# A change to a kernel

A Trainium2 kernel in Tile. Each change is traced through the code before it is run; then its result is given, and at the end why.

## The inputs

From the reference program:

~~~python
D_MODEL = 2048
BATCH = 1
SEQ = 256
DEPTH = 1
GRID_W = 64
WIN_H = 8
WIN_W = 16
Q_BLOCK = 128
HEAD_DIM = 128
NA_WIDTH = D_MODEL // 2
NA_HEADS = NA_WIDTH // HEAD_DIM
SSM_WIDTH = D_MODEL // 4
SSM_CH = 16
SSM_GROUPS = SSM_WIDTH // SSM_CH
SSM_STATE = 64
MEM_WIDTH = D_MODEL // 4
MEM_HEADS = 4
MEM_HEAD_DIM = MEM_WIDTH // MEM_HEADS
N_MEM = 256
MIX_WIDTH = NA_WIDTH + SSM_WIDTH + MEM_WIDTH
IN_WIDTH = 3 * NA_WIDTH + SSM_WIDTH + MEM_WIDTH
D_FF = 4 * D_MODEL
EPS = 1e-6
DT_MIN = 1e-3
DT_MAX = 1e-1
LAM_RE_MAX = -1e-4
kernel_name = "hybrid_natten_s5_memory_block"
_first_inputs = setup_inputs
_narrow_inputs = setup_inputs
~~~

The reference program's inputs, by name, type and shape:

~~~text
x: float32 [1, 256, 2048]
mem: float32 [1, 256, 2048]
norm_mix_pre: float32 [1, 2048]
w_in: float32 [1, 2048, 4096]
na_rpb: float32 [1, 8, 15, 31]
ssm_lam_re: float32 [1, 2, 32, 64]
ssm_lam_im: float32 [1, 2, 32, 64]
ssm_log_dt: float32 [1, 2, 32]
ssm_b_re: float32 [1, 2, 32, 64, 16]
ssm_b_im: float32 [1, 2, 32, 64, 16]
ssm_c_re: float32 [1, 2, 32, 16, 64]
ssm_c_im: float32 [1, 2, 32, 16, 64]
ssm_d: float32 [1, 32, 16]
w_glu: float32 [1, 512, 512]
b_glu: float32 [1, 512]
mem_norm: float32 [1, 2048]
w_mem_kv: float32 [1, 2048, 1024]
out_norm_na: float32 [1, 1024]
out_norm_ssm: float32 [1, 512]
out_norm_mem: float32 [1, 512]
w_out: float32 [1, 2048, 2048]
norm_mix_post: float32 [1, 2048]
norm_mlp_pre: float32 [1, 2048]
w_ff1: float32 [1, 2048, 8192]
w_ff2: float32 [1, 8192, 2048]
norm_mlp_post: float32 [1, 2048]
~~~

## The kernel

This version passes the check below. Parts that the changes do not touch are left out, as marked.

~~~python
import math
from contextlib import ExitStack
import numpy as np
import concourse.bass as bass
import concourse.tile as tile
from concourse import mybir
from concourse._compat import with_exitstack
from concourse.masks import make_identity
F32 = mybir.dt.float32
F32R = mybir.dt.float32r
I32 = mybir.dt.int32
AF = mybir.ActivationFunctionType
ALU = mybir.AluOpType
AX = mybir.AxisListType
PSUM = bass.MemoryType.PSUM
S = 256
D = 2048
KT = D // 128
DFF = 4 * D
GRID_W = 64
WIN_H = 8
WIN_W = 16
NAH = 8
MEMH = 4
EPS = 1e-6
LAM_RE_MAX = -1e-4
NB = S // 4
LEV = 6
SCALE = 128 ** -0.5
MASKED = -3.0e38
CH = 8
G1 = 6
HALF = DFF // 2 // 128
LASTK = 12
MARGIN = 200.0
MARGIN1 = 1200.0
SH_V = 1e9
SH_G = 500.0
BACK_V, BACK_G, BACK_A, BACK_TREE = 2600.0, 4000.0, 3000.0, 1700.0
WARM0, WARM1 = 7, 10
SUM_LAG = 5000.0
LAM_BACK = 900.0
GLU_AT = 2
V_PRE, V_MEM, V_NA, V_SSM, V_MO, V_POST, V_MLP, V_BGLU, V_D, NV = 0, 16, 32, 40, 44, 48, 64, 80, 84, 88
def plan():
    p = []
    def k_outer(m, cols, rows=KT):
        for k in range(rows):
            p.extend((m, k, c) for c in cols)
    def out_outer(m, cols, ks):
        for c in cols:
            p.extend((m, k, c) for k in ks)
# ... lines 53 to 61 left out
    for ks in (range(12, 16), range(8), range(8, 12)):
        for o in range(4):
            if o == GLU_AT and len(ks) == 8:
                out_outer("w_glu", range(4), range(4))
            for k in ks:
# ... lines 67 to 79 left out
def stream(mats):
    p = plan()
    out = np.empty((len(p) // CH, 128, CH, 128), np.float32)
    flat = {n: w.reshape(w.shape[0] // 128, 128, w.shape[1] // 128, 128) for n, w in mats.items()}
    for i, (m, k, c) in enumerate(p):
        out[i // CH, :, i % CH, :] = flat[m][k, :, c, :]
    return out.reshape(len(p) // CH, 128, CH * 128)
@with_exitstack
def hybrid_kernel(ctx: ExitStack, tc: tile.TileContext, A: dict, out: bass.AP, dbg=None):
    nc = tc.nc
    ctx.enter_context(tc.manual_schedule())
    mult, add, sub = ALU.mult, ALU.add, ALU.subtract
    clk = dict(V=0.0, G=0.0, A=0.0, E=0.0)
    chain = [None, 0.0]
    def book(e, cost):
        t = max(clk[e], clk["E"])
        if chain[0] is not None and chain[0] != e:
            t = max(t, chain[1])
        clk[e] = t + cost
        if chain[0] is not None:
            chain[:] = [e, t + cost + MARGIN]
    class Engine:
        def __init__(self, e, raw):
            self.e, self.raw = e, raw
        def __getattr__(self, name):
            f = getattr(self.raw, name)
            e = self.e
            def call(o, *a, **kw):
# ... lines 108 to 110 left out
                if e == "E":
# ... lines 112 to 116 left out
                    else:
                        c = max(n, 128) * 1.69 * (0.31 if m == 32 else 1.0) if n > 4 else 110.0
                elif name == "tensor_reduce":
                    c = 80 + 1.04 * a[0].shape[1] * a[0].shape[2]
                elif e == "A":
                    c = (205 + 0.83 * n + (80 if isinstance(kw.get("scale"), bass.AP) or "bias" in kw else 0)
                         + (186 if "accum_out" in kw else 0))
                elif e == "V":
                    c = (72 if n > 64 else 140) + n * {"tensor_copy": 0.52, "reciprocal": 8.0, "tensor_tensor_scan": 1.04,
                                   "tensor_scalar": 0.76, "memset": 0.3}.get(name, 1.04)
                else:
                    c = 155 + n * {"tensor_scalar": 0.9, "memset": 0.0, "tensor_copy": 1.6}.get(name, 2.1)
                if e == "V" and n > 64 and name == "tensor_tensor" and any(
                        abs(x.ap[-1][0]) >= 4 for x in (o, a[0]) if x.ap[-1][1] > 1):
                    c += 0.9 * n
# ... lines 132 to 134 left out
    V, G, ACT, PE = (Engine(e, r) for e, r in zip("VGAE", (nc.vector, nc.gpsimd, nc.scalar, nc.tensor)))
    const = ctx.enter_context(tc.tile_pool(name="const", bufs=1))
    wpool = ctx.enter_context(tc.tile_pool(name="wpool", bufs=3))
    small = ctx.enter_context(tc.tile_pool(name="small", bufs=4))
    ps = ctx.enter_context(tc.tile_pool(name="ps", bufs=1, space=PSUM))
    def acc():
        return ps.tile([128, 512], F32, name="acc", tag="bank", bufs=6)
    def att():
        return ps.tile([128, 512], F32, name="att", tag="bank", bufs=6)
    def big():
        return ps.tile([128, 1024], F32, name="big", tag="big", bufs=1)
    def tt(eng, o, a, b, op):
        eng.tensor_tensor(o, a, b, op=op)
    def stt(o, a, s, b, op0, op1):
        V.scalar_tensor_tensor(o, a, s, b, op0=op0, op1=op1)
    def ts(o, a, s1, op0, s2=None, op1=None, eng=None):
        if op1 is None:
            (eng or V).tensor_scalar(o, a, s1, None, op0=op0)
        else:
            (eng or V).tensor_scalar(o, a, s1, s2, op0=op0, op1=op1)
    def act(o, i, f=AF.Copy, **kw):
        ACT.activation(o, i, f, **kw)
    def split_task(h, l, src, g):
        act(h, src, AF.Copy, scale=g)
        yield
        stt(l, src, g, h.bitcast(F32), mult, sub)
    def split(h, l, src, g):
        act(h, src, AF.Copy, scale=g)
        stt(l, src, g, h.bitcast(F32), mult, sub)
    BD2 = const.tile([128, 2, 6, 128], F32, name="BD2")
    V.memset(BD2.rearrange("p a b c -> p (a b c)"), 0.0)
    BD = BD2[:, 0]
    vecs = const.tile([128, NV], F32, name="vecs")
    nc.scalar.dma_start(vecs, A["vecs"])
    dummy = small.tile([128, 2], F32, name="dummy", bufs=1)
    act(dummy, BD[:, 0, 0:2], AF.Exp)
    lam = const.tile([128, 3, 32], F32, name="lam")
    nc.scalar.dma_start(lam, A["lam"])
    def keep_warm(p, n):
        for _ in range(n):
            PE.matmul(p[:, 0:128], BD[:, 0, :], BD[:, 1, :], start=True, stop=True, skip_group_check=True)
    keep_warm(acc(), WARM0)
    ident = const.tile([128, 128], F32, name="ident")
    make_identity(nc, ident)
    ones = const.tile([128, 2], F32, name="ones")
    G.memset(ones, 1.0)
    mhalf = const.tile([128, 2], F32, name="mhalf")
    G.memset(mhalf, -0.5)
    pmask = const.tile([128, 2], F32, name="pmask")
    V.tensor_reduce(pmask, ident.rearrange("p (a j c) -> p j a c", a=4, j=2), axis=AX.XY, op=add)
    def col(base, i=0):
        return vecs[:, base + i:base + i + 1]
    tasks = []
    BACK = dict(V=BACK_V, G=BACK_G, A=BACK_A, v=BACK_TREE)
    def spawn(gen, pri=1, uses="VA", after=None):
        i = sum(1 for t in tasks if t[0] <= pri)
        tasks.insert(i, [pri, gen, clk[after] + MARGIN + MARGIN1 if after else clk["E"], uses])
        return gen
    def live(gen):
        return any(t[1] is gen for t in tasks)
    def step(t):
        chain[:] = ["", clk["E"]]
        try:
            more = next(t[1])
            t[2] = clk["E"] if more or not chain[0] else chain[1] + (MARGIN1 if t[0] <= 1 else 0.0)
        except StopIteration:
            tasks[:] = [u for u in tasks if u is not t]
            more = False
        chain[0] = None
        return more
    def tick():
        for t in list(tasks):
            more = t[2] <= clk["E"]
            while more and all(clk[e.upper()] - clk["E"] < BACK[e] for e in t[3]):
                more = step(t)
    def drain(g):
        while live(g):
            me = next(t for t in tasks if t[1] is g)
            was = dict(clk)
            clk["E"] = max(clk["E"], me[2])
            step(me)
            if clk == was:
                for t in list(tasks):
                    if t is not me:
                        step(t)
                if clk == was:
                    clk["E"] += 500.0
    def after(ns):
        t = clk["E"] + ns
        while clk["E"] < t:
            yield
    def wait_for(g):
        while live(g):
            yield
    def done(e):
        t = clk[e] + MARGIN
        while clk["E"] < t:
            yield
    wsrc = A["w"]
    NCHUNK = wsrc.shape[0]
    AHEAD, PREF = 2, 3
# ... lines 236 to 246 left out
    def cuts(c):
        return [0, 256, 512, CH * 128] if c == 0 else [0, CH * 128]
    def w_dma(upto):
        while W.nd <= min(upto, NCHUNK - 1):
            c = W.nd
            for f in before_dma.pop(c, ()):
                f()
            W.raw[c] = wpool.tile([128, CH * 128], F32, name="wraw", tag="wraw", bufs=3)
            for a, b in zip(cuts(c), cuts(c)[1:]):
                nc.sync.dma_start(W.raw[c][:, a:b], wsrc[c][:, a:b])
            W.nd += 1
    def conv_high(c):
        w_dma(c)
        for f in before_conv.pop(c, ()):
            f()
        keep = LASTK // 2 if c >= NCHUNK - LASTK // 2 else 0
        W.con[c] = tuple((hold[0] if keep else wpool).tile([128, CH * 128], F32R, name=n, tag=n, bufs=keep or 3)
                         for n in ("wh", "wl"))
        if c:
            act(W.con[c][0], W.raw[c])
    def conv_low(c):
        h, l = W.con[c]
        r = W.raw.pop(c)
        for a, b in zip(cuts(c), cuts(c)[1:]):
            if c == 0:
                act(h[:, a:b], r[:, a:b])
            tt(V, l[:, a:b], r[:, a:b], h[:, a:b].bitcast(F32), sub)
        W.end[c] = max(clk["A"], clk["V"])
        w_dma(c + PREF)
    def w_conv(upto):
        while W.nv <= min(upto, NCHUNK - 1):
            conv_high(W.nv)
            conv_low(W.nv)
            W.nv += 1
# ... lines 281 to 296 left out
    def mm3(o, wh, wl, xh, xl, start, stop):
        PE.matmul(o, wh, xh, start=start, stop=False, skip_group_check=True)
        PE.matmul(o, wh, xl, start=False, stop=False, skip_group_check=True)
        PE.matmul(o, wl, xh, start=False, stop=stop, skip_group_check=True)
    def mm_tok(o, fh, fl, wh, wl, start, stop):
        PE.matmul(o, fh, wh, start=start, stop=False, skip_group_check=True)
        PE.matmul(o, fh, wl, start=False, stop=False, skip_group_check=True)
        PE.matmul(o, fl, wh, start=False, stop=stop, skip_group_check=True)
    def rms(srcs, inv, name, bank=att, bcast=True, root=None, copy=True):
        v = small.tile([128, 2], F32, name="rv", tag="rv")
# ... lines 307 to 316 left out
        r = const.tile([128, 2], F32, name="rs_" + name)
# ... lines 318 to 329 left out
        b = const.tile([128, 256], F32, name="rb_" + name, tag="rb", bufs=3)
# ... lines 331 to 333 left out
    def run(g):
        while True:
            try:
                next(g)
            except StopIteration as e:
                return e.value
    def rsqrt(r, v):
        h = small.tile([128, 2], I32, name="rh", tag="rh")
        y = small.tile([128, 2], F32, name="ry", tag="ry")
        t = small.tile([128, 2], F32, name="rt", tag="rt")
        ts(h, v.bitcast(I32), 1, ALU.logical_shift_right)
        ts(y.bitcast(I32), h, -1.0, mult, 1597463007.0, add)
        ts(v, v, 0.5, mult)
        for i in range(3):
            tt(V, t, y, y, mult)
            stt(t, t, 1.0 if i < 2 else -1.0, v, mult, mult)
            stt(r if i == 2 else y, t, -1.5 if i < 2 else 1.5, y, add, mult)
    def rsqrt_pool(r, v):
        n = v.shape[1]
        y = small.tile([128, 2], F32, name="ry", tag="ry")[:, 0:n]
        t = small.tile([128, 2], F32, name="rt", tag="rt")[:, 0:n]
        tt(G, y, v, mhalf[:, 0:n], ALU.pow)
        tt(V, t, y, y, mult)
        stt(t, t, -0.5, v, mult, mult)
        stt(r, t, 1.5, y, add, mult)
    A1 = ExitStack()
    A2 = ExitStack()
    a1 = A1.enter_context(tc.tile_pool(name="a1", bufs=1, side="left"))
    a2 = A2.enter_context(tc.tile_pool(name="a2", bufs=1, side="right"))
    xH = a1.tile([128, KT, 256], F32R, name="xH", tag="x16", bufs=2)
    xL = a1.tile([128, KT, 256], F32R, name="xL", tag="x16", bufs=2)
    xst, mst = {}, {}
    sums = {}
    def x_in(k0, k1):
        q = k0 // 8
        if q not in xst:
            xst[q] = a2.tile([128, 8, 256], F32, name="xst", tag="AB", bufs=2)
        nc.sync.dma_start(xst[q][:, k0 - 8 * q:k1 - 8 * q, :], A["xT"][:, k0:k1, :])
    def m_in(q):
        mst[q] = a1.tile([128, 4, 256], F32, name="mst", tag="xst", bufs=2)
        nc.sync.dma_start(mst[q], A["memT"][:, 4 * q:4 * q + 4, :])
    def sumsq(name, src, eng=None, **kw):
        if name not in sums:
            sums[name] = a1.tile([128, 256], F32, name="sum_" + name, tag="sums", bufs=2)
            act(sums[name], src, AF.Square, **kw)
            return
        q = a1.tile([128, 256], F32, name="sq", tag="sq", bufs=2)
        act(q, src, AF.Square, **kw)
        tt(G, sums[name], sums[name], q, add)
    def x_prep(k):
        src = xst[k // 8][:, k % 8, :]
        split(xH[:, k, :], xL[:, k, :], src, col(V_PRE, k))
    tokst, part = {}, {}
    TOK = D // 2
    def tok_in(name, i):
        tokst[name, i] = a1.tile([128, TOK], F32, name="tokst", tag="v", bufs=2)
        t, h = i // 2, i % 2
        nc.sync.dma_start(tokst[name, i], A[name][:, t, h * TOK:(h + 1) * TOK])
    def tok_sum(name, i):
        if name not in part:
            part[name] = small.tile([128, 2, 2], F32, name="part_" + name, bufs=1)
        t, h = i // 2, i % 2
        q = tokst.pop((name, i))
        act(q, q, AF.Square, accum_out=part[name][:, t, h:h + 1])
    memS = {}
    def m_prep(k):
        src = mst[k // 4][:, k % 4, :]
        m = a1.tile([128, 2, 256], F32R, name="memS", tag="asb", bufs=4)
        memS[k] = m
        split(m[:, 0, :], m[:, 1, :], src, col(V_MEM, k))
    def at(table, c, f, *a):
        table.setdefault(c, []).append(lambda: f(*a))
# ... lines 406 to 420 left out
    def t32(name):
        return const.tile([128, 32], F32, name=name)
    lr, th, lbr, lbi, cfr, cfi = (t32(n) for n in ("lr", "th", "lbr", "lbi", "cfr", "cfi"))
    pw = a2.tile([128, LEV, 3, 32], F32, name="pw")
    def s32(name):
        return small.tile([128, 32], F32, name=name, tag=name, bufs=1)
    def gs(eng, o, a, s1, op0, s2=None, op1=None):
        if s2 is None and eng is G:
            s2, op1 = 0.0, add
        lam_ops[eng.e].append(lambda: ts(o, a, s1, op0, s2, op1, eng=eng))
    def gt(eng, o, a, b, op):
        lam_ops[eng.e].append(lambda: tt(eng, o, a, b, op))
    def gst(eng, o, a, c, b, op0, op1):
        if eng is V:
            lam_ops["V"].append(lambda: stt(o, a, c, b, op0, op1))
        else:
            u = s32("u")
            gs(G, u, a, c, op0)
            gt(G, o, u, b, op1)
    def horner(eng, p, x, cs):
        gs(eng, p, x, cs[0], mult)
        for c in cs[1:]:
            gst(eng, p, p, c, x, add, mult)
    def nearest(eng, k, x, f):
        gs(eng, k, x, f, mult, 12582912.0, add)
        gs(eng, k, k, -12582912.0, add)
    def minus(eng, r, x, k, parts):
        for i, c in enumerate(parts):
            gst(eng, r, k, -c, x if i == 0 else r, mult, add)
    def exp32(o, x):
        t, n, r = s32("et"), s32("ek"), s32("er")
        ni = small.tile([128, 32], I32, name="eni", tag="eni", bufs=1)
        gs(V, o, x, 88.0, ALU.min, -87.0, ALU.max)
        nearest(V, n, o, 1.4426950408889634)
        minus(V, r, o, n, (0.693359375, -2.12194440054690583e-4))
        gs(V, ni, n, 127.0, add, 8388608.0, mult)
        horner(V, t, r, [1.0 / math.factorial(i) for i in range(7, 0, -1)])
        gst(V, o, t, 1.0, ni.bitcast(F32), add, mult)
    lam_ops = dict(V=[], G=[])
    def lam_list():
        LR, LI, LD = lam[:, 0, :], lam[:, 1, :], lam[:, 2, :]
# ... lines 462 to 521 left out
    def lam_task(e):
        if e == "V":
            lam_list()
        else:
            yield from until(lambda: den_done)
        for f in lam_ops[e]:
            f()
            while clk[e] > clk["E"] + LAM_BACK:
                yield
    W0, CC, XS = {}, {}, {}
    def bcd(x, u0, n, k):
        return x[:, 8 * u0:8 * (u0 + n)][:, None, :, None].to_broadcast([128, 2, 8 * n, k])
    uT = a2.tile([128, 4, 256], F32, name="uT")
    U4 = a2.tile([128, 16, NB], F32, name="U4")
    wx = a2.tile([128, 8, 4, 2, 16], F32, name="wx")
    V.memset(wx.rearrange("p n l j b -> p (n l j b)"), 0.0)
    loaded = {}
    def load_b(ut):
        W0[ut] = a2.tile([128, 2, 2, 4, 2, 16], F32, name="W0", tag="W0", bufs=2)
        raw = W0[ut].rearrange("p d c q j b -> p (d c q j b)")[:, 0:256]
        nc.sync.dma_start(raw, A["b"][:, ut])
        loaded[ut] = raw, clk["E"] + 6000.0
    def prep_b(ut):
        yield from until(lambda: ut in loaded and clk["E"] > loaded[ut][1])
        raw = loaded[ut][0]
        w = a2.tile([128, 2, 2, 4, 4, 16], F32, name="W", tag="W", bufs=1)
        par = a2.tile([128, 4, 2, 2, 4], F32, name="par", tag="par", bufs=1)
        for i, x in enumerate((cfr, cfi, lbr, lbi)):
            act(par[:, i], x[:, 8 * ut:8 * ut + 8].rearrange("p (d q) -> p d q", d=2)[:, :, None, :]
                .to_broadcast([128, 2, 2, 4]))
        yield from done("A")
        for l in range(4):
            o = w[:, :, :, :, l, :]
            src = (w[:, :, :, :, l - 1, :].rearrange("p d c q b -> p (d c q) b") if l
                   else raw.rearrange("p (n b) -> p n b", b=16))
            r_, i_ = (par[:, 2 * min(l, 1) + i].rearrange("p d c q -> p (d c q)")[:, :, None].to_broadcast([128, 16, 16])
                      for i in range(2))
            t = a2.tile([128, 2, 2, 4, 16], F32, name="pt", tag="pt", bufs=1)
            tt(V, t.rearrange("p d c q b -> p (d c q) b"), src, i_, mult)
            tt(V, o.rearrange("p d c q b -> p (d c q) b"), src, r_, mult)
            tt(V, o[:, :, 0], o[:, :, 0], t[:, :, 1], sub)
            tt(V, o[:, :, 1], o[:, :, 1], t[:, :, 0], add)
            yield True
        yield from done("V")
        act(W0[ut].rearrange("p d c q j b -> p (d c q) j b"),
            w[:, :, :, :, 0, :].rearrange("p d c q b -> p (d c q) b")[:, :, None, :].to_broadcast([128, 16, 2, 16]))
        w0_done.add(ut)
        if ut % 2 == 0:
            XS[ut // 2] = a2.tile([128, 2, 16, NB], F32, name="XS", tag="AB", bufs=2)
        for d in range(2):
            for j in range(2):
                h = slice(64 * j, 64 * j + 64)
                act(wx[h, :, ::-1 if d == 0 else 1, j, :], w[h, d].rearrange("p c q l b -> p (c q) l b"))
            yield
            wt = a2.tile([128, 2, 4, 128], F32, name="W1T", tag="W1T", bufs=2)
            for c in range(2):
                p = att()
                for q in range(4):
                    PE.transpose(p[:, q * 128:(q + 1) * 128], wx[:, 4 * c + q].rearrange("p l j b -> p (l j b)"), ident)
                act(wt[:, c].rearrange("p q m -> p (q m)"), p)
            spawn(incr(ut, d, wt, clk["A"] + MARGIN), 2, "A")
            yield
        yield from until(lambda: (ut, 1) in xs_part)
    def incr(ut, d, wt, t0):
        yield from until(lambda: ssm_done and clk["E"] > t0 and (d == 0 or (ut, 0) in xs_part))
        p = att()
        X = p.rearrange("p (c q m) -> p c q m", c=2, q=4)
        for c in range(2):
            for q in range(4):
                PE.matmul(X[:, c, q, :], wt[:, c, q, :], U4[:, 4 * ut + q, :], start=True, stop=True,
                          skip_group_check=True)
        c0 = 8 * (ut % 2) + 4 * d
        act(XS[ut // 2][:, :, c0:c0 + 4, ::-1 if d else 1], X)
        xs_part.add((ut, d))
        yield
    CCs = [a2.tile([128, 64, 32], F32, name="CC", tag=f"CC{i}") for i in range(2)]
    for t in CCs:
        G.memset(t.rearrange("p n b -> p (n b)"), 0.0)
    def prep_c(ut):
        cw = a2.tile([128, 4, 2, 8, 16], F32, name="Cw", tag="ps" if ut < 2 else "W", bufs=1)
# ... lines 602 to 605 left out
        for l in range(1, 4):
            C, L = cw[:, l - 1], cw[:, l]
            t = a2.tile([128, 2, 8, 16], F32, name="pt", tag="pt", bufs=1)
            tt(V, t, C, bcd(lbi, ut, 1, 16), mult)
            tt(V, L, C, bcd(lbr, ut, 1, 16), mult)
            tt(V, L[:, 0], L[:, 0], t[:, 1], add)
            tt(V, L[:, 1], L[:, 1], t[:, 0], sub)
            yield True
        yield from done("V")
        for j in range(2):
            h = slice(64 * j, 64 * j + 64)
            act(CCs[ut % 2][h, :, 16 * j:16 * j + 16], cw[h].rearrange("p l c q b -> p (l c q) b"))
        CC[ut] = CCs[ut % 2].rearrange("p (l c q) b -> p l c q b", l=4, c=2)
        yield
    def k0(ut):
        p = att()
        cc = CC[ut]
        for d in range(2):
            for q in range(4):
                for c in range(2):
                    PE.matmul(p[32 * q:32 * q + 32, 96 * d:96 * d + 96],
                              W0[ut][:, d, c, q].rearrange("p j b -> p (j b)"),
                              cc[:, 0:3, c, 4 * d + q, :], start=(c == 0), stop=(c == 1), skip_group_check=True,
                              tile_position=(0, 32 * q))
        BD = BD2[:, ut % 2]
        for q in range(4):
            r = slice(32 * q, 32 * q + 32)
            for j in range(2):
                act(BD[r, 0:6, 32 * q + 16 * j:32 * q + 16 * j + 16],
# ... lines 635 to 637 left out
    def tree(g):
        X = XS[g]
        cols = slice(16 * g, 16 * g + 16)
        for up, l in [(1, l) for l in range(LEV)] + [(0, l) for l in range(LEV - 2, -1, -1)]:
            h = 1 << l
            d0 = 2 * h - 1 if up else 3 * h - 1
            n = len(range(d0, NB, 2 * h))
            dst, src = X[:, :, :, d0::2 * h], X[:, :, :, d0 - h:NB - h:2 * h]
            t = a2.tile([128, 2, 16, NB // 2], F32, name="ps", tag="ps", bufs=1)[:, :, :, 0:n]
            tt(V, t, src[:, ::-1], pw[:, l, 0:2, cols][:, :, :, None].to_broadcast([128, 2, 16, n]), mult)
            yield True
            tt(V, dst, dst, t, add)
            yield True
            tt(V, t, src, pw[:, l, 2, cols][:, None, :, None].to_broadcast([128, 2, 16, n]), mult)
            yield True
            tt(V, dst, dst, t, add)
            yield True
        yield from done("V")
    yg = uT
    yHL = {}
    def ssm_out(ut):
        p = att()
        BD = BD2[:, ut % 2]
        for n, (m, i, k, o) in enumerate(((0, 0, 3, 0), (3, 1, 3, 1), (1, 0, 2, 1), (4, 2, 2, 1), (2, 0, 1, 2),
                                          (5, 3, 1, 1))):
            PE.matmul(p[:, o * NB:(o + k) * NB], BD[:, m, :], uT[:, ut, i * NB:(i + k) * NB], start=(n == 0),
                      stop=False, skip_group_check=True)
        H = XS[ut // 2]
        for i in range(4):
            for d in range(2):
                l = (i + 1) % 4 if d == 0 else (4 - i) % 4
                for c in range(2):
                    for q in range(4):
                        h = H[:, c, 8 * (ut % 2) + 4 * d + q, :]
                        if d == 0:
                            o0, h = (1, h[:, 0:NB - 1]) if l else (0, h)
                        else:
                            o0, h = (0, h[:, NB - 2::-1]) if l else (0, h[:, ::-1])
                        n = NB - 1 if l else NB
                        PE.matmul(p[32 * q:32 * q + 32, i * NB + o0:i * NB + o0 + n], CC[ut][:, l, c, 4 * d + q, :],
                                  h, start=False, stop=(i == 3 and d == 1 and c == 1), skip_group_check=True,
                                  tile_position=(0, 32 * q))
        y = yg[:, ut, :]
        t = a2.tile([128, 256], F32, name="gt", tag="gt", bufs=1)
        stt(y, y, col(V_D, ut), p[:, 0:256], mult, add)
        out_done.add(ut)
        yield
        act(t, y, AF.Square)
        yield
        ts(t, t, 0.044715, mult, 1.0, add, eng=G)
        tt(G, t, t, y, mult)
        yield
        act(t, t, AF.Tanh, scale=math.sqrt(2.0 / math.pi))
        yield
        stt(yg[:, ut, :], t, 1.0, y, add, mult)
        if dbg:
            dbg(f"y{ut}", y)
        yield
    ssm_done = []
    prepc, k0s, trees, out_done, w0_done, xs_part = (set() for _ in range(6))
    lam_done, pw_done, den_done = [], [], []
    def until(f):
        while not f():
            yield
    def b_task():
        yield from until(lambda: lam_done)
        for ut in range(4):
            yield from prep_b(ut)
    def c_task():
        yield from until(lambda: lam_done)
        for ut in range(4):
            yield from until(lambda: ut < 2 or ut - 2 in out_done and (3, 1) in xs_part)
            yield from prep_c(ut)
            prepc.add(ut)
    def tree_task():
        for g in range(2):
            yield from until(lambda: pw_done and (2 * g + 1, 1) in xs_part and len(prepc) >= 2)
            yield from tree(g)
            trees.add(g)
    def k0_task():
        for ut in range(4):
            yield from until(lambda: ut in prepc and ut in w0_done and (ut < 2 or ut - 2 in out_done))
            yield from k0(ut)
            k0s.add(ut)
            if ut < 2:
                load_b(ut + 2)
    def ssm_task():
        for ut in range(4):
            yield from until(lambda: ut // 2 in trees and ut in k0s)
            yield from ssm_out(ut)
        yield from ssm_fin()
    def ssm_fin():
        yHL["H"] = a2.tile([128, 4, 256], F32R, name="yH", tag="AB", bufs=2)
        yHL["L"] = a2.tile([128, 4, 256], F32R, name="yL", tag="AB", bufs=2)
        half = const.tile([128, 1], F32, name="half")
        V.memset(half, 0.5)
        for ut in range(4):
            yield from split_task(yHL["H"][:, ut, :], yHL["L"][:, ut, :], yg[:, ut, :], half)
    def att_task(qk, vt, bias, hl, name, gcol):
        q, k = qk[:, 0, :], qk[:, 1, :]
        p = att()
        for t in range(2):
            PE.matmul(p[:, t * 256:(t + 1) * 256], q[:, t * 128:(t + 1) * 128], k, start=True, stop=True,
                      skip_group_check=True)
        P = a1.tile([128, 2, 256], F32, name="P", tag="asb", bufs=4)
        Pf = P.rearrange("p a b -> p (a b)")
        if bias is None:
            ts(Pf, p, -SCALE, mult)
        else:
            stt(Pf, p, -SCALE, bias.rearrange("p a b -> p (a b)"), mult, sub)
        mn = small.tile([128, 2], F32, name="mn", tag="mn")
        sm = small.tile([128, 2], F32, name="sm", tag="sm")
        V.tensor_reduce(mn, P, axis=AX.X, op=ALU.min)
        for t in range(2):
            act(P[:, t, :], P[:, t, :], AF.Exp, bias=mn[:, t:t + 1], scale=-1.0, accum_out=sm[:, t:t + 1])
        yield
        V.reciprocal(sm, sm)
        yield
        for t in range(2):
            act(P[:, t, :], P[:, t, :], AF.Copy, scale=sm[:, t:t + 1])
        yield
        p = att()
        for kt in range(2):
            for t in range(2):
                PE.transpose(p[:, kt * 256 + t * 128:kt * 256 + (t + 1) * 128], P[:, t, kt * 128:(kt + 1) * 128],
                             ident)
        PT = a1.tile([128, 2, 256], F32, name="PT", tag="asb", bufs=4)
        act(PT.rearrange("p a b -> p (a b)"), p)
        yield
        p = att()
        for kt in range(2):
            PE.matmul(p[:, 0:256], vt[:, kt, :], PT[:, kt, :], start=(kt == 0), stop=(kt == 1),
                      skip_group_check=True)
        if gcol is None:
            act(hl, p[:, 0:256])
        else:
            act(hl[0], p[:, 0:256], AF.Copy, scale=gcol)
        sumsq(name, p[:, 0:256])
        yield
        if gcol is not None:
            stt(hl[1], p[:, 0:256], gcol, hl[0].bitcast(F32), mult, sub)
            yield
    for ut in range(2):
        at(before_dma, 5 + ut, load_b, ut)
    spawn(lam_task("V"), 2, "V")
# ... lines 783 to 788 left out
    def rx_task():
        st_rx["t"], st_rx["b"] = yield from rms(part["xt"], 1.0 / D, "x")
    pu = big()
    pq = [att(), att()]
    def g0out(o):
        return pu[:, o * 256:(o + 1) * 256] if o < 4 else pq[(o - 4) // 2][:, (o % 2) * 256:(o % 2) * 256 + 256]
    for k in range(KT):
        if k == 13:
            rx = spawn(rx_task(), pri=1)
        for o in range(8):
            wh, wl = take(1)
            mm3(g0out(o), wh, wl, xH[:, k, :], xL[:, k, :], start=(k == 0 and o % 2 == 0), stop=(k == KT - 1))
    qkm = a1.tile([128, MEMH, 2, 256], F32, name="qkm")
    drain(rx)
    def g0_evac():
        b = st_rx["b"]
        tt(V, uT, pu.rearrange("p (a b) -> p a b", a=4), b[:, None, :].to_broadcast([128, 4, 256]), mult)
        for j in range(2):
            tt(V, qkm[:, 2 * j:2 * j + 2, 0, :], pq[j].rearrange("p (a b) -> p a b", a=2),
               b[:, None, :].to_broadcast([128, 2, 256]), mult)
        yield
        for q in range(4):
            for i in range(4):
                o = U4[32 * i:32 * i + 32, q:16:4, :]
                s = uT[32 * q:32 * q + 32, :, i * NB:(i + 1) * NB]
                act(o, s)
            if q == 1:
                yield
        ssm_done.append(1)
        if dbg:
            dbg("uT", uT.rearrange("p a b -> p (a b)"))
        yield
    ge = spawn(g0_evac(), pri=1)
    def rm_task():
        st_rx["mt"], st_rx["mb"] = yield from rms(part["mt"], 1.0 / D, "m")
    pk = [acc(), acc()]
    pv = [acc(), acc()]
    def mem_k(k):
        for o in range(4):
            wh, wl = take(1)
            m = memS[k]
            mm3(pk[o // 2][:, (o % 2) * 256:(o % 2) * 256 + 256], wh, wl, m[:, 0, :], m[:, 1, :],
                start=(k == 0 and o % 2 == 0), stop=(k == KT - 1))
    def mem_v(k):
        wh, wl = take(4)
        m = memS[k]
        for t in range(2):
            s = slice(t * 128, (t + 1) * 128)
            mm_tok(pv[t], m[:, 0, s], m[:, 1, s], wh, wl, start=(k == 0), stop=(k == KT - 1))
    for k in range(KT):
# ... lines 839 to 849 left out
    mixm = a1.tile([128, 2, MEMH, 256], F32R, name="mixm", tag="mix")
    yna = a1.tile([128, NAH, 256], F32, name="yna")
    rsX, rbX = st_rx["t"], st_rx["b"]
    memt = []
    vm = a1.tile([128, 2, 512], F32, name="v", tag="v", bufs=2)
    for j in range(2):
        tt(V, qkm[:, 2 * j:2 * j + 2, 1, :], pk[j].rearrange("p (a b) -> p a b", a=2),
           st_rx["mb"][:, None, :].to_broadcast([128, 2, 256]), mult)
    for t in range(2):
        act(vm[:, t, :], pv[t], AF.Copy, scale=st_rx["mt"][:, t:t + 1])
    def mem_task():
        for h in range(MEMH):
            yield from att_task(qkm[:, h], vm[:, :, h * 128:(h + 1) * 128], None, (mixm[:, 0, h, :], mixm[:, 1, h, :]),
                                "mo", col(V_MO, h))
        yield from after(SUM_LAG)
        st_rx["mo"], _ = yield from rms([sums["mo"]], 1.0 / 512, "mo", bcast=False)
    mt = spawn(mem_task(), pri=1, after="V")
    naT = []
    biasT = {}
    def load_bias(h):
        biasT[h] = a1.tile([128, 2, 256], F32, name="bias", tag="xst", bufs=2)
        nc.sync.dma_start(biasT[h], A["bias"][h])
    for g in range(2):
        pv2 = [acc(), acc()]
        for k in range(KT):
            wh, wl = take(4)
            for t in range(2):
                s = slice(t * 128, (t + 1) * 128)
                mm_tok(pv2[t], xH[:, k, s], xL[:, k, s], wh, wl, start=(k == 0), stop=(k == KT - 1))
        vt = a1.tile([128, 2, 512], F32, name="v", tag="v", bufs=2)
        for t in range(2):
            act(vt[:, t, :], pv2[t], AF.Copy, scale=rsX[:, t:t + 1])
        for h in range(4 * g, 4 * g + 4):
            load_bias(h)
# ... lines 884 to 889 left out
            qk = a1.tile([128, 2, 256], F32, name="qk", tag="qk", bufs=2)
            tt(V, qk, pp.rearrange("p (a b) -> p a b", a=2), rbX[:, None, :].to_broadcast([128, 2, 256]), mult)
            hh = h % 4
            naT.append(spawn(att_task(qk, vt[:, :, hh * 128:(hh + 1) * 128], biasT[h], yna[:, h, :], "na", None),
                             pri=1, after="V"))
    drain(mt)
    acc1 = a1.tile([128, 2, D], F32, name="acc1", tag="x16", bufs=2)
    mixn = a1.tile([128, 2, NAH, 256], F32R, name="mixn", tag="x16", bufs=2)
    def na_fin():
        for h in range(NAH):
            yield from wait_for(naT[h])
            yield from split_task(mixn[:, 0, h, :], mixn[:, 1, h, :], yna[:, h, :], col(V_NA, h))
    def na_rms():
        yield from wait_for(nf)
        yield from after(SUM_LAG)
        st_rx["na"], _ = yield from rms([sums["na"]], 1.0 / 1024, "na", bcast=False)
    nf = spawn(na_fin(), pri=1)
    nr = spawn(na_rms(), pri=1)
    def out_group(mh, ml, n):
        po = [acc(), acc()]
        for k in range(n):
            wh, wl = take(4)
            for t in range(2):
                s = slice(t * 128, (t + 1) * 128)
                mm_tok(po[t], mh[:, k, s], ml[:, k, s], wh, wl, start=(k == 0), stop=(k == n - 1))
        return po
    def quarter(o):
        return slice(o * 512, (o + 1) * 512)
    for o in range(4):
        po = out_group(mixm[:, 0], mixm[:, 1], 4)
# ... lines 920 to 923 left out
    def glu():
# ... lines 925 to 931 left out
        def fin():
            hb = const.tile([128, 4], F32, name="hb")
            ts(hb, vecs[:, V_BGLU:V_BGLU + 4], 0.5, mult)
            g4 = const.tile([128, 4], F32, name="g4")
            ts(g4, vecs[:, V_SSM:V_SSM + 4], 0.25, mult)
            m = a1.tile([128, 2, 4, 256], F32R, name="mixs", tag="mix")
            mixs["H"], mixs["L"] = m[:, 0], m[:, 1]
            for o in range(4):
                t = a2.tile([128, 256], F32, name="gt", tag="gt", bufs=1)
                act(t, pz[o // 2][:, (o % 2) * 256:(o % 2) * 256 + 256], AF.Tanh, bias=hb[:, o:o + 1], scale=0.5)
                stt(yg[:, o, :], t, 1.0, yg[:, o, :], add, mult)
                sumsq("s", yg[:, o, :], scale=0.25)
                split(mixs["H"][:, o, :], mixs["L"][:, o, :], yg[:, o, :], g4[:, o:o + 1])
                yield True
            yield
            st_rx["s"], _ = yield from rms([sums["s"]], 1.0 / 512, "s", bcast=False)
            if dbg:
                dbg("ys", yg.rearrange("p a b -> p (a b)"))
        return spawn(fin(), pri=0)
    def post1(o, po):
        yield from wait_for(nr)
        for t in range(2):
            a = acc1[:, t, quarter(o)]
            stt(a, po[t], st_rx["na"][:, t:t + 1], a, mult, add)
        yield
    gl = None
    for o in range(4):
# ... lines 959 to 961 left out
        if o == 2:
            drain(nr)
        p1 = spawn(post1(o, out_group(mixn[:, 0], mixn[:, 1], NAH)), 1)
    drain(p1)
    drain(gl)
    A2.close()
    X1 = ExitStack()
    x1 = X1.enter_context(tc.tile_pool(name="xp", bufs=1, side="right")).tile([128, 2, D], F32, name="x1")
    def load_x1(o, t):
        nc.sync.dma_start(x1[:, t, quarter(o)], A["xt"][:, t, quarter(o)])
# ... lines 972 to 977 left out
    s1 = small.tile([128, 2, 4], F32, name="s1", bufs=1)
    gpost = {}
    def load_post(o):
        gpost[o] = a1.tile([128, 512], F32, name="gpost", tag="xst", bufs=2)
        nc.sync.dma_start(gpost[o], A["post"][:, quarter(o)].to_broadcast([128, 512]))
    for o in range(2):
        load_post(o)
    r1, v1 = (small.tile([128, 2], F32, name=n, bufs=1) for n in ("r1", "v1"))
    def evac2(t, c, p):
        a = acc1[:, t, c]
        stt(a, p, st_rx["s"][:, t:t + 1], a, mult, add)
    def square2(t, c, total):
        a = acc1[:, t, c]
        q = a1.tile([128, 512], F32, name="sq2", tag="asb", bufs=4)[:, c.start % 512:(c.stop - 1) % 512 + 1]
        act(q, a, AF.Square, accum_out=total)
    def post2(o, po):
        for t in range(2):
            evac2(t, quarter(o), po[t])
        yield
        for t in range(2):
            square2(t, quarter(o), s1[:, t, o:o + 1])
            a = acc1[:, t, quarter(o)]
            tt(G, a, a, gpost[o], mult)
        if o < 2:
            load_post(o + 2)
        yield
# ... lines 1004 to 1009 left out
    sx = small.tile([128, 1], F32, name="sx", bufs=1)
# ... lines 1011 to 1027 left out
    V.tensor_reduce(v1, s1, axis=AX.X, op=add)
# ... lines 1029 to 1031 left out
    B = ExitStack()
    bp = B.enter_context(tc.tile_pool(name="bp", bufs=1, side="right"))
    hs = bp.tile([128, KT, 2, 256], F32R, name="hs")
    hT = {}
    def x1_part(c):
        for t in range(2):
            if c.stop <= 256:
                stt(x1[:, t, c], acc1[:, t, c], r1[:, t:t + 1], x1[:, t, c], mult, add)
            else:
                if c.start >= 1536:
                    stt(acc1[:, t, c], acc1[:, t, c], r1[:, t:t + 1], gpost[3][:, c.start - 1536:c.stop - 1536], mult, mult)
                else:
                    act(acc1[:, t, c], acc1[:, t, c], AF.Copy, scale=r1[:, t:t + 1])
                tt(G, x1[:, t, c], x1[:, t, c], acc1[:, t, c], add)
    def h_turn(k):
        p = att()
        for t in range(2):
            PE.transpose(p[:, t * 128:(t + 1) * 128], x1[:, t, k * 128:(k + 1) * 128], ident)
        hT[k] = p
    def h_high(k):
        act(hs[:, k, 0, :], hT[k][:, 0:256], AF.Copy, scale=col(V_MLP, k))
    def h_low(k):
        stt(hs[:, k, 1, :], hT[k][:, 0:256], col(V_MLP, k), hs[:, k, 0, :].bitcast(F32), mult, sub)
    def h_prep(k):
        h_turn(k)
        h_high(k)
        h_low(k)
    def ff1(p, wh, wl, k, start, stop):
        PE.matmul(p[:, 0:512], wh, hs[:, k].rearrange("p a b -> p (a b)"), start=start, stop=False,
                  skip_group_check=True)
        PE.matmul(p[:, 256:512], wl, hs[:, k, 0, :], start=False, stop=stop, skip_group_check=True)
# ... lines 1063 to 1079 left out
    for k in range(KT):
# ... lines 1081 to 1083 left out
        for o in range(G1):
            wh, wl = take(1)
            if k == 0:
                PE.matmul(pg[o][:, 0:256], wh, hs[:, k, 0, :], start=True, stop=False, skip_group_check=True)
                low.append((wh, wl))
            else:
                ff1(pg[o], wh, wl, k, False, k == KT - 1)
        for i in range(2):
            for o, w in enumerate(low):
                PE.matmul(pg[o][:, 256:512], w[1 - i], hs[:, k, i, :], start=False, stop=False, skip_group_check=True)
        if k == 0:
            h_prep(2)
        if k < 6:
            x1_part(slice(256 * k + 512, 256 * k + 768))
    A1.close()
    C = ExitStack()
    cp = C.enter_context(tc.tile_pool(name="cp", bufs=1, side="left"))
    fH = cp.tile([128, HALF, 256], F32R, name="fH", tag="fH")
    fL = cp.tile([128, HALF, 256], F32R, name="fL", tag="fL")
    facc = cp.tile([128, 2, D], F32, name="facc")
    g3t = {}
    def load_g3(o):
        g3t[o] = cp.tile([128, 512], F32, name="g3", tag="g3", bufs=2)
        nc.sync.dma_start(g3t[o], A["g3"][:, o * 512:(o + 1) * 512].to_broadcast([128, 512]))
    fs = small.tile([128, 2, 4], F32, name="fs", bufs=1)
    def f_evac(p, o):
        r, f = (cp.tile([128, 512], F32, name=n, tag=n, bufs=2)[:, 0:256] for n in ("fr", "ff"))
        act(r, p[:, 0:256])
        tt(V, r, r, p[:, 256:512], add)
        stt(f, r, 0.0, r, ALU.max, mult)
        yield
        act(fH[:, o, :], f)
        tt(V, fL[:, o, :], f, fH[:, o, :].bitcast(F32), sub)
    def g1_evac():
        for o in range(G1):
            yield from f_evac(pg[o], o)
            yield
    s3 = small.tile([128, 2, 4], F32, name="s3", bufs=1)
    def x1_task():
        for o in range(4):
            for t in range(2):
                q = cp.tile([128, 512], F32, name="ff", tag="ff", bufs=2)
                act(q, x1[:, t, quarter(o)], AF.Square, accum_out=s3[:, t, o:o + 1])
            yield
        V.tensor_reduce(vb, s3, axis=AX.X, op=add)
        ts(vb, vb, 1.0 / D, mult, EPS, add)
        rsqrt_pool(rt, vb)
    rt, r22, r24, vb, v, y, tn, r = (small.tile([128, 2], F32, name=n, bufs=1)
                                 for n in ("rt2", "r22", "r24", "vb", "fv", "fy", "ft", "fr2"))
    def fin_pre():
        load_g3(3)
        tt(V, r22, rt, rt, mult)
        stt(r24, r22, 1.0 / D, r22, mult, mult)
        V.tensor_reduce(vb, fs[:, :, 0:3], axis=AX.X, op=add)
        tt(V, vb, vb, r24, mult)
        ts(vb, vb, EPS, add)
    def fin(t, p):
        s = slice(t, t + 1)
        f, q = (cp.tile([128, 512], F32, name=n, tag=n, bufs=2) for n in ("fr", "ff"))
        act(q, p, AF.Square, accum_out=fs[:, t, 3:4])
        stt(v[:, s], fs[:, t, 3:4], r24[:, s], vb[:, s], mult, add)
        tt(V, f, p, g3t[3], mult)
        tt(G, y[:, s], v[:, s], mhalf[:, s], ALU.pow)
        tt(V, tn[:, s], y[:, s], y[:, s], mult)
        stt(tn[:, s], tn[:, s], -0.5, v[:, s], mult, mult)
        tt(G, y[:, s], y[:, s], r22[:, s], mult)
        stt(r[:, s], tn[:, s], 1.5, y[:, s], add, mult)
        for o in range(4):
            c = slice(o * 512, (o + 1) * 512)
            stt(facc[:, t, c], facc[:, t, c] if o < 3 else f, r[:, s], x1[:, t, c], mult, add)
            nc.sync.dma_start(out[t, :, c], facc[:, t, c])
    fe = []
    ge = spawn(g1_evac(), 2)
    for half in range(2):
        o0 = G1 if half == 0 else 0
        for o in range(o0, HALF):
            if half == 0 and o == o0 + 10:
                drain(ge)
            if len(fe) > 1:
# ... lines 1163 to 1171 left out
        else:
            drain(xt)
            B.close()
            E = ExitStack()
            hold.append(E.enter_context(tc.tile_pool(name="hp", bufs=1, side="right")))
        for o in range(4):
# ... lines 1178 to 1187 left out
            for k in range(HALF):
                wh, wl = take(4)
                for t in range(2):
                    if t == 1 and half == 1 and o == 3 and k >= HALF - LASTK:
                        held[k] = wh, wl
                        continue
                    s = slice(t * 128, (t + 1) * 128)
                    mm_tok(po[t], fH[:, k, s], fL[:, k, s], wh, wl, start=(s0 and k == 0), stop=(s1 and k == HALF - 1))
            c = slice(o * 512, (o + 1) * 512)
            if half == 1 and o < 3:
                load_g3(o)
            if held:
# ... lines 1200 to 1203 left out
            if o < 3:
                for t in range(2):
                    if half == 0:
                        act(facc[:, t, c], po[t])
                    else:
                        tt(V, facc[:, t, c], po[t], facc[:, t, c], add)
                        q = cp.tile([128, 512], F32, name="ff", tag="ff", bufs=2)
                        act(q, facc[:, t, c], AF.Square, accum_out=fs[:, t, o:o + 1])
                        tt(G, facc[:, t, c], facc[:, t, c], g3t[o][:, :], mult)
        if half == 0:
            fH = cp.tile([128, HALF, 256], F32R, name="fH", tag="fH")
            fL = cp.tile([128, HALF, 256], F32R, name="fL", tag="fL")
    E.close()
    X1.close()
    C.close()
PERM = np.concatenate([np.arange(i, S, 4) for i in range(4)])
def arrange(inputs):
    I = {k: np.asarray(v) for k, v in inputs.items()}
    f = lambda n: I[n][0]
    def fmajor(a):
        return np.ascontiguousarray(a.T.reshape(KT, 128, a.shape[0]).transpose(1, 0, 2))
    def cols(v):
        return v.reshape(-1, 128).T
    A = {}
    A["w"] = stream({n: f(n) for n in ("w_in", "w_mem_kv", "w_glu", "w_out", "w_ff1", "w_ff2")})
    A["xT"] = fmajor(I["x"][0][PERM])
    A["memT"] = fmajor(I["mem"][0])
    A["vecs"] = np.ascontiguousarray(np.concatenate(
        [cols(f(n)) for n in ("norm_mix_pre", "mem_norm", "out_norm_na", "out_norm_ssm", "out_norm_mem",
                              "norm_mix_post", "norm_mlp_pre", "b_glu")] + [cols(f("ssm_d").reshape(-1))], axis=1))
    A["xt"] = np.ascontiguousarray(I["x"][0][PERM].reshape(2, 128, D).transpose(1, 0, 2))
    A["mt"] = np.ascontiguousarray(I["mem"][0].reshape(2, 128, D).transpose(1, 0, 2))
    A["post"] = np.ascontiguousarray(f("norm_mix_post").reshape(1, D))
    A["g3"] = np.ascontiguousarray(f("norm_mlp_post").reshape(1, D))
    def per_state(v):
        return v.reshape(2, 4, 4, 2, 64).transpose(3, 4, 1, 0, 2).reshape(128, 32)
    ldt = np.broadcast_to(f("ssm_log_dt")[:, :, None], (2, 32, 64))
    A["lam"] = np.ascontiguousarray(np.stack([per_state(f("ssm_lam_re")), per_state(f("ssm_lam_im")), per_state(ldt)],
                                             axis=1))
    def blocks(re, im, axis):
        return np.stack([a.reshape(2, 4, 4, 2, 64, 16).transpose(3, 4, 1, 0, 2, 5).reshape(128, 4, 2, 4, 16)
                         for a in (re, im)], axis=axis)
    A["b"] = np.ascontiguousarray(blocks(f("ssm_b_re"), f("ssm_b_im"), 3).reshape(128, 4, 256))
    c = blocks(f("ssm_c_re").transpose(0, 1, 3, 2), f("ssm_c_im").transpose(0, 1, 3, 2), 2).reshape(128, 4, 2, 8, 16)
    A["c"] = np.ascontiguousarray(c)
    rows = S // GRID_W
    kh, kw = min(WIN_H, rows), WIN_W
    t = np.arange(S)
    r, c = t // GRID_W, t % GRID_W
    r0, c0 = np.clip(r - kh // 2, 0, rows - kh), np.clip(c - kw // 2, 0, GRID_W - kw)
    inside = ((r[None] >= r0[:, None]) & (r[None] < r0[:, None] + kh)
              & (c[None] >= c0[:, None]) & (c[None] < c0[:, None] + kw))
    dr = np.clip(r[None] - r[:, None] + WIN_H - 1, 0, 2 * WIN_H - 2)
    dc = np.clip(c[None] - c[:, None] + WIN_W - 1, 0, 2 * WIN_W - 2)
    b = np.where(inside[None], f("na_rpb")[:, dr, dc], np.float32(MASKED))
    b = b[:, PERM][:, :, PERM].reshape(NAH, 2, 128, S).transpose(0, 2, 1, 3)
    A["bias"] = np.ascontiguousarray(b.astype(np.float32, copy=False))
    return A
def kernel(**inputs):
    import concourse.bacc as bacc
    from concourse.bass_utils import run_bass_kernel_spmd
    arrays = {f"in_{k}_dram": v for k, v in arrange(inputs).items()}
    nc = bacc.Bacc("TRN2", target_bir_lowering=False, num_devices=1)
    A = {k[3:-5]: nc.dram_tensor(k, v.shape, mybir.dt.from_np(v.dtype), kind="ExternalInput").ap()
         for k, v in arrays.items()}
    out = nc.dram_tensor("out_0_dram", (2, 128, D), F32, kind="ExternalOutput").ap()
    with tile.TileContext(nc) as tc:
        hybrid_kernel(tc, A, out)
    r = run_bass_kernel_spmd(nc, [arrays], core_ids=[0])
    y = np.asarray(r.results[0]["out_0_dram"])
    return np.ascontiguousarray(y.reshape(4, NB, D).transpose(1, 0, 2)).reshape(1, S, D)
~~~

## The check

Each version is built for the chip and then run in the instruction-level simulator with its race detector on. The run must end, and the outputs must be finite and agree with the reference within bounds. A version can fail by a data race, a semaphore race, a deadlock, NaN or inf, wrong values, a read of memory that it has not written, or a refusal by the build. The simulator fills memory that was never written with NaN and refuses most reads of bytes that still belong to an earlier tile. Tile gives a tile its slot at its first write; tiles of one tag take their slots in the order in which the code first writes them, while other ready work may be reordered; a deadlock over slots is found when the kernel is built.

## Change 1, to the kernel above

~~~diff
--- before.py
+++ after.py
@@ -28,6 +28,7 @@
 LEV = 6
 SCALE = 128 ** -0.5
 MASKED = -3.0e38
+WIN_K = 160
 CH = 8
 G1 = 6
 HALF = DFF // 2 // 128
@@ -653,7 +654,7 @@
             tt(V, dst, dst, t, add)
             yield True
         yield from done("V")
-    yg = uT
+    yg = U4.rearrange("p (u q) n -> p u (q n)", u=4)
     yHL = {}
     def ssm_out(ut):
         p = att()
@@ -677,7 +678,7 @@
                         PE.matmul(p[32 * q:32 * q + 32, i * NB + o0:i * NB + o0 + n], CC[ut][:, l, c, 4 * d + q, :],
                                   h, start=False, stop=(i == 3 and d == 1 and c == 1), skip_group_check=True,
                                   tile_position=(0, 32 * q))
-        y = yg[:, ut, :]
+        y = uT[:, ut, :]
         t = a2.tile([128, 256], F32, name="gt", tag="gt", bufs=1)
         stt(y, y, col(V_D, ut), p[:, 0:256], mult, add)
         out_done.add(ut)
@@ -689,7 +690,9 @@
         yield
         act(t, t, AF.Tanh, scale=math.sqrt(2.0 / math.pi))
         yield
-        stt(yg[:, ut, :], t, 1.0, y, add, mult)
+        yield from until(lambda: (3, 1) in xs_part)
+        stt(yg[:, ut, :].rearrange("p (c r) -> p r c", c=16), t.rearrange("p (r c) -> p r c", c=16), 1.0,
+            y.rearrange("p (r c) -> p r c", c=16), add, mult)
         if dbg:
             dbg(f"y{ut}", y)
         yield
@@ -736,15 +739,19 @@
     def att_task(qk, vt, bias, hl, name, gcol):
         q, k = qk[:, 0, :], qk[:, 1, :]
         p = att()
+        n = 256 if bias is None else WIN_K
+        P = a1.tile([128, 2, 256], F32, name="P", tag="asb", bufs=4)
+        if n < 256:
+            G.memset(P[:, 0, n:256], 0.0)
         for t in range(2):
-            PE.matmul(p[:, t * 256:(t + 1) * 256], q[:, t * 128:(t + 1) * 128], k, start=True, stop=True,
-                      skip_group_check=True)
-        P = a1.tile([128, 2, 256], F32, name="P", tag="asb", bufs=4)
+            PE.matmul(p[:, t * 256:t * 256 + n], q[:, t * 128:(t + 1) * 128], k[:, t * (256 - n):t * (256 - n) + n],
+                      start=True, stop=True, skip_group_check=True)
+        if bias is None:
+            ts(P.rearrange("p a b -> p (a b)"), p, -SCALE, mult)
+        else:
+            stt(P[:, :, 0:n], p.rearrange("p (a b) -> p a b", a=2)[:, :, 0:n], -SCALE, bias, mult, sub)
         Pf = P.rearrange("p a b -> p (a b)")
-        if bias is None:
-            ts(Pf, p, -SCALE, mult)
-        else:
-            stt(Pf, p, -SCALE, bias.rearrange("p a b -> p (a b)"), mult, sub)
+        P = P[:, :, 0:n]
         mn = small.tile([128, 2], F32, name="mn", tag="mn")
         sm = small.tile([128, 2], F32, name="sm", tag="sm")
         V.tensor_reduce(mn, P, axis=AX.X, op=ALU.min)
@@ -759,14 +766,18 @@
         p = att()
         for kt in range(2):
             for t in range(2):
-                PE.transpose(p[:, kt * 256 + t * 128:kt * 256 + (t + 1) * 128], P[:, t, kt * 128:(kt + 1) * 128],
-                             ident)
+                a, b = max(t * 128, kt * (256 - n)), min(t * 128 + 128, kt * (256 - n) + n)
+                k0 = t * n + kt * 128
+                o = kt * n + a - kt * (256 - n)
+                r = slice(a - t * 128, b - t * 128)
+                PE.transpose(p[:, o:o + b - a], Pf[r, k0:k0 + 128], ident[r, r])
         PT = a1.tile([128, 2, 256], F32, name="PT", tag="asb", bufs=4)
-        act(PT.rearrange("p a b -> p (a b)"), p)
+        act(PT.rearrange("p a b -> p (a b)")[:, 0:2 * n], p[:, 0:2 * n])
         yield
         p = att()
         for kt in range(2):
-            PE.matmul(p[:, 0:256], vt[:, kt, :], PT[:, kt, :], start=(kt == 0), stop=(kt == 1),
+            PE.matmul(p[:, kt * (256 - n):kt * (256 - n) + n], vt[:, kt, :],
+                      PT.rearrange("p a b -> p (a b)")[:, kt * n:kt * n + n], start=(kt == 0), stop=(kt == 1),
                       skip_group_check=True)
         if gcol is None:
             act(hl, p[:, 0:256])
@@ -802,10 +813,14 @@
     drain(rx)
     def g0_evac():
         b = st_rx["b"]
-        tt(V, uT, pu.rearrange("p (a b) -> p a b", a=4), b[:, None, :].to_broadcast([128, 4, 256]), mult)
         for j in range(2):
             tt(V, qkm[:, 2 * j:2 * j + 2, 0, :], pq[j].rearrange("p (a b) -> p a b", a=2),
                b[:, None, :].to_broadcast([128, 2, 256]), mult)
+        yield
+        for u in range(4):
+            tt(V, uT[:, u].rearrange("p (r c) -> p c r", c=16),
+               pu[:, u * 256:(u + 1) * 256].rearrange("p (c r) -> p c r", c=16), b.rearrange("p (c r) -> p c r", c=16),
+               mult)
         yield
         for q in range(4):
             for i in range(4):
@@ -867,7 +882,7 @@
     naT = []
     biasT = {}
     def load_bias(h):
-        biasT[h] = a1.tile([128, 2, 256], F32, name="bias", tag="xst", bufs=2)
+        biasT[h] = a1.tile([128, 2, WIN_K], F32, name="bias", tag="xst", bufs=2)
         nc.sync.dma_start(biasT[h], A["bias"][h])
     for g in range(2):
         pv2 = [acc(), acc()]
@@ -1216,7 +1231,8 @@
     E.close()
     X1.close()
     C.close()
-PERM = np.concatenate([np.arange(i, S, 4) for i in range(4)])
+PERM = np.arange(S).reshape(4, 16, 4).transpose(1, 2, 0).reshape(S)
+assert GRID_W == 64
 def arrange(inputs):
     I = {k: np.asarray(v) for k, v in inputs.items()}
     f = lambda n: I[n][0]
@@ -1256,7 +1272,10 @@
     dr = np.clip(r[None] - r[:, None] + WIN_H - 1, 0, 2 * WIN_H - 2)
     dc = np.clip(c[None] - c[:, None] + WIN_W - 1, 0, 2 * WIN_W - 2)
     b = np.where(inside[None], f("na_rpb")[:, dr, dc], np.float32(MASKED))
-    b = b[:, PERM][:, :, PERM].reshape(NAH, 2, 128, S).transpose(0, 2, 1, 3)
+    b = b[:, PERM][:, :, PERM]
+    outside = ~inside[PERM][:, PERM]
+    assert outside[:128, WIN_K:].all() and outside[128:, :S - WIN_K].all()
+    b = np.stack([b[:, :128, :WIN_K], b[:, 128:, S - WIN_K:]], axis=2)
     A["bias"] = np.ascontiguousarray(b.astype(np.float32, copy=False))
     return A
 def kernel(**inputs):
@@ -1271,4 +1290,6 @@
         hybrid_kernel(tc, A, out)
     r = run_bass_kernel_spmd(nc, [arrays], core_ids=[0])
     y = np.asarray(r.results[0]["out_0_dram"])
-    return np.ascontiguousarray(y.reshape(4, NB, D).transpose(1, 0, 2)).reshape(1, S, D)
+    out = np.empty((1, S, D), np.float32)
+    out[0, PERM] = y.reshape(S, D)
+    return out
~~~

### Trace

1. The hunks in order.
- `WIN_K = 160`: a new constant.
- `yg` becomes a view of `U4` ([128,16,64] seen as [128,4,256]).
- `ssm_out`: `y` stays in `uT`; the final `stt` waits for `(3, 1) in xs_part` and writes `yg` through a permuted view.
- `att_task`, first part: `n`; `P` (tag `asb`) is allocated earlier; a GpSimd memset of `P[:, 0, n:256]`; narrower score matmuls into a `bank` tile; `Pf` is the flat view; `P` is cut to `0:n`.
- `att_task`, second part: transposes with partition range `r`, source column `k0`, output column `o`; a narrower copy into `PT`; narrower value matmuls.
- `g0_evac`: the `uT` evacuation from `pu` (tag `big`) is split in four and permuted, after the `qkm` writes.
- `load_bias`: tile [128,2,160], tag `xst`.
- `PERM`, the bias cut with its assert, and the output scatter on the host.

2. `PERM`. Token s = 64r + 4a + j; `transpose(1, 2, 0)` gives position 16a + 4j + r = 4·col + r, with col = 4a + j the grid column. Positions 0..127 are columns 0..31, positions 128..255 columns 32..63. Does the assert hold? `rows` = 4 and `kh` = 4, so all rows are inside. Query column 31 has `c0` = 23 and keys up to column 38, position 155 < 160. Query column 32 has `c0` = 24, position 96 = S − WIN_K. Both halves hold. The bias becomes [8,128,2,160], which matches `biasT`. `out[0, PERM] = y.reshape(S, D)` inverts the gather `I["x"][0][PERM]`.

3. Order inside `uT`. The write view `"p (r c) -> p c r", c=16` has uT index 16r' + c' with r' in 0..15; the source `"p (c r) -> p c r", c=16` has position 16c' + r'. With position 16a + 4j + r: c' = a, r' = 4j + r, uT index = 64j + 16r + a. The old order put token s at 64(s mod 4) + s div 4 = 64j + 16r + a. They agree, so the `U4` copies and `ssm_out` see the old layout. The final `stt` writes `yg` position 16c + r' from `t` index 16r' + c, the inverse map. `b` is taken in position order through the same view as `pu`.

4. `yg` over `U4`. `yg[:, ut]` covers `U4[:, 4ut:4ut+4, :]`, read by `incr(ut, d)`. Is every `incr` traced before the overwrite? `prep_b(ut)` ends with `until((ut, 1) in xs_part)` and `incr(ut, 1)` waits for `(ut, 0)`, so `(3, 1)` implies all eight. Tile orders the write after those reads on one tile. `ssm_fin` and `fin` read `yg` after four writes that cover it. `prep_b` waits on nothing from `ssm_out`; `load_b(2)`, `load_b(3)` come from `k0_task` at ut 0, 1, so the new wait forms no cycle.

5. Memory heads, n = 256. The score matmul reads `k[:, 0:256]`. For the transposes a = 128t, b = 128t + 128, `k0` = 256t + 128kt, `o` = 256kt + 128t, `r` = 0:128. These are the old operands. The value matmuls cover `p[:, 0:256]` as before.

6. Neighbourhood heads, n = 160, scores. t = 0 writes `p[:, 0:160]` from keys 0:160; t = 1 writes `p[:, 256:416]` from keys 96:256. The `stt` reads exactly these columns, one PSUM input. `P[:, 0, 0:160]` is `Pf` columns 0:160, and `P[:, 1, 0:160]` is `Pf` columns 256:416, because the tile is still [128,2,256]. The memset is on SBUF, legal for GpSimd, and zeroes `Pf` 160:256. Columns 416:512 stay unwritten.

7. The transposes, n = 160, `k0 = t * n + kt * 128`.
- kt 0, t 0: a 0, b 128, `k0` 0, `o` 0, `r` 0:128. Keys 0:128 of query block 0, as needed.
- kt 0, t 1: a 128, b 160, `k0` 160, `o` 128, `r` 0:32. Reads `Pf[0:32, 160:288]`.
- kt 1, t 0: a 96, b 128, `k0` 128, `o` 160, `r` 96:128. Reads `Pf[96:128, 128:256]`: keys 128:160, then zeros, as needed.
- kt 1, t 1: a 128, b 256, `k0` 288, `o` 192, `r` 0:128. Reads `Pf[:, 288:416]`.

A suspicion: does stride `n` miss block 1, which sits at 256? Key j of block 1 is at column 256 + (j − 96) = 160 + j. Keys 0:128 map to 160:288: 96 zeros from the memset, then keys 96:128. Keys 128:256 map to 288:416. Both `k0` values are right, and no read reaches 416.

Are the dropped queries harmless? Query positions 160+ are columns 40+, `c0` ≥ 32, no key below 128. Positions below 96 are columns ≤ 23, last key column 30, below position 128. Nothing is lost. The outputs fill `p[:, 0:320]` without gaps, which is what the copy into `PT` reads.

8. Row tiles in that bank. The kt 0, t 1 transpose has operands at partitions 0:32; the next TensorE instruction, kt 1, t 0, has `Pf[96:128, ...]` and `ident[96:128, 96:128]`. Each writes all 128 output partitions of the same `att()` tile, columns 128:160 and 160:192, one 2 KiB bank. The Trainium skill, page "TensorE: Matmul & The Clock Gate", states that the row of the tile position follows the operands' start partition and that such matmuls run concurrently, starting about 4 ns apart. These two are therefore row tiles (0, 0) and (96, 0) with 32 rows each, adjacent in the queue. The Trainium skill, page "PSUM — Partial Sum Buffer", states that different row tiles must not access one bank at once, that software must synchronise them, and that two such writes into one bank and quadrant raise the collision error at four or more fp32 columns; here there are 32. What orders them? They touch disjoint columns of `p`, read data already waited for by the first transpose, and Tile gives two TensorE instructions in one bank queue order only. No line puts a wait or a separate tile between them. Program order of start and end does not prevent the overlap. This is a bank conflict in each of the eight heads.

9. Is the operand at partition 96 legal? Position 96 is allowed for these operands of 32 partitions, and both operands start at 96. No `tile_position` is passed; how the builder derives it is not in the printed lines, and `__getattr__`/`call` are partly left out.

10. Value matmuls. kt 0 writes columns 0:160 with `start=True`, which clears the bank's written-bits and sets those of 0:160. kt 1 writes 96:256 with `start=False` from `PT` flat 160:320 (queries 96:256): it adds on 96:160 and overwrites on 160:256. Columns 0:256 are all written before `act(hl, ...)` and `sumsq`.

11. Slots of `asb`. In the neighbourhood heads `P` is now first written by the memset, a few instructions earlier in the same task step; the order among `asb` tiles is unchanged. GpSimd may block on the slot, whose previous readers were traced earlier and do not depend on later GpSimd work. Space does not grow. In `g0_evac` the extra `yield` delays the `uT` evacuation from `pu`, the `U4` copies and `ssm_done`.

12. Weighing. Indices, coverage and values close in steps 2 to 7 and 10. The fault found is step 8: two unsynchronised 32-row transposes from different row tiles into one bank, met at the first neighbourhood head on every schedule. A build refusal over the partition-96 operand would come earlier but is not shown by the printed lines. The forecast is a PSUM bank conflict.

Verdict before the run: it fails with a data race (chance of passing: 36 in 100).

### Result

The version failed with a data race.

~~~text
PsumBankConflict: PSUM bank conflict (core 0): PE WRITE(att_2211) and the earlier PE WRITE(att_2211) both use PSUM bank 4, partitions 0-31, and nothing orders them: the earlier instruction is PE instruction #1117 and engine PE is only synchronized with PE instructions through #1069. PSUM collision: two Tensor Engine matmuls from different row tiles (stationary operands at SBUF partitions 0 and 96, tiling mode 32x128) write the same PSUM bank quadrant (partitions 0-127 and 0-127) without ordering. The PE array runs different row tiles of one tiling mode concurrently; on trn2 this is NRT error 1004 (PSUM_COLLISION) at 4 or more fp32 columns per matmul and silently wrong sums at 1-2 columns.
Prior Instruction I-2213 :  PE Matmult wait:S[Pool_49]>=107 out=[dt.float32@att_2211_set+128:[[512, 128], [1, 32]]] in=[dt.float32@ident_85_set:[[128, 32], [1, 32]], dt.float32@P_2043_set+160:[[512, 32], [1, 128]]] start_tensor_calc=True stop_tensor_calc=True is_transpose=True tile_size=(32, 128) tile_position=(0, 0) 
Current Instruction I-2214 :  PE Matmult out=[dt.float32@att_2211_set+160:[[512, 128], [1, 32]]] in=[dt.float32@ident_85_set+12384:[[128, 32], [1, 32]], dt.float32@P_2043_set+49280:[[512, 32], [1, 128]]] start_tensor_calc=True stop_tensor_calc=True is_transpose=True tile_size=(32, 128) tile_position=(96, 0) 
~~~

## Trying a fix

Step 8 found this fault: I-2213 is its kt 0, t 1 transpose, row tile (0, 0), `P` offset 160, and I-2214 its kt 1, t 0 transpose, row tile (96, 0), same `att_2211`. Both must contract over all 128 partitions, selecting queries by columns of `ident`.

~~~diff
--- before.py
+++ after.py
@@ -771,5 +771,9 @@
                 o = kt * n + a - kt * (256 - n)
                 r = slice(a - t * 128, b - t * 128)
-                PE.transpose(p[:, o:o + b - a], Pf[r, k0:k0 + 128], ident[r, r])
+                if b - a == 128:
+                    PE.transpose(p[:, o:o + b - a], Pf[:, k0:k0 + 128], ident)
+                else:
+                    PE.matmul(p[:, o:o + b - a], Pf[:, k0:k0 + 128], ident[:, r], start=True, stop=True,
+                              skip_group_check=True)
         PT = a1.tile([128, 2, 256], F32, name="PT", tag="asb", bufs=4)
         act(PT.rearrange("p a b -> p (a b)")[:, 0:2 * n], p[:, 0:2 * n])
~~~

The two narrow products now use all 128 rows, so no row tiles remain. Column j of `ident[:, r]` picks query r.start + j. Unselected rows meet zeros and must be finite: `Pf` columns 128:288 are written on every partition. `start=True` keeps the other columns' data, and nothing accumulates there. The remaining risks are fp32 matmul rounding, which should be small, and a later fault in the value matmuls or in the `yg` reuse that the stop hid. Chance of passing: 82 in 100.

The patched version passed the check.

The pass confirms that without 32-row tiles the collision is gone and the matmul products stay within bounds, in the simulator only (the patched version was not run on a chip). The patch cures the fault; it gives up transpose mode for two of the four block products. "Both must contract over all 128 partitions" is too strong: by the same rule separate PSUM tiles, or a wait between the two, would also answer it (neither was tried).

## Why change 1 failed

The rule stands in the message and in the Trainium skill, "PSUM — Partial Sum Buffer", which agree: different row tiles of one tiling mode may not write one bank and quadrant at once, disjoint columns included. At four or more fp32 columns this raises error 1004, so a run of the failing version on a chip should fail too (not tried). The earlier kernel transposed all 128 partitions, so it had no row tiles here.

The trace in hindsight. Step 8 decided it. One clause there is false: "read data already waited for by the first transpose". The first transpose reads `Pf` columns 0:128 only; I-2213 reads 160:288 and carries its own `wait:S[Pool_49]>=107`, likely for the memset. That wait precedes both instructions of the pair and does not separate them.

Step 9 rested on unprinted builder behaviour; the message settles it, showing a build that succeeded with `tile_position=(96, 0)`. The patched version keeps the code of steps 2 to 4, 6, 10 and 11, the offsets `k0` and `o` of step 7, and at `n` = 256 the transposes of step 5 with the same operands. Its pass supports those steps in the simulator only.

To carry over. When a change narrows a TensorE transpose or matmul to a partition slice, list the start partition and the row count of the operands of neighbouring TensorE instructions; different row tiles of one tiling mode writing one PSUM bank and quadrant need a wait or an explicit drain between them, or separate banks, even on disjoint columns, unless, as in the patch, the products use all 128 rows.
